# A change to a kernel

A Trainium2 kernel in Tile. Each change is traced through the code before it is run; then its result is given, and at the end why.

## The inputs

From the reference program:

~~~python
D_MODEL = 1024
BATCH = 1
SEQ = 256
DEPTH = 2
CTX_LEN = 256
GRID_W = 64
EPS = 1e-6
ADA_CHUNKS = 9
D_FF = 2816
FFN_RESIDUAL_WEIGHT = 0.5
D_MIX = D_MODEL
MLA_HEADS = 8
NOPE_DIM = 64
ROPE_DIM = 32
AXIS_DIM = ROPE_DIM // 2
QK_HEAD_DIM = NOPE_DIM + ROPE_DIM
V_HEAD_DIM = 64
Q_LORA = 384
KV_LORA = 256
ATT_WIDTH = MLA_HEADS * V_HEAD_DIM
ROPE_BASE = 10000.0
Q_BLOCK = 128
SG_GROUPS = 4
SG_GROUP_DIM = 64
SG_WIDTH = SG_GROUPS * SG_GROUP_DIM
CHUNK = 128
CONV_WIDTH = 256
CONV_K = 3
OFF_KV = Q_LORA
OFF_KPE = OFF_KV + KV_LORA
OFF_SG = OFF_KPE + ROPE_DIM
OFF_CONV = OFF_SG + 2 * SG_WIDTH
MIX_IN_DIM = OFF_CONV + 3 * CONV_WIDTH
kernel_name = 'hybrid_mla_sgu_shortconv_macaron_dit'
_drawn_inputs = setup_inputs
def setup_inputs(seed: int = 0) -> dict:
    key = jax.random.key(seed)
    ks = iter(jax.random.split(key, 40))
    def nrm(shape, scale):
        return jax.random.normal(next(ks), shape, jnp.float32) * scale
    def gain(shape):
        return 1.0 + nrm(shape, 0.02)
    L, D = DEPTH, D_MODEL
    return {
        'x': nrm((BATCH, SEQ, D), 1.0),
        'c': nrm((BATCH, D), 1.0),
        'ctx': nrm((BATCH, CTX_LEN, D), 1.0),
        'c_ctx': nrm((D,), 1.0),
        'w_ada': nrm((L, D, ADA_CHUNKS * D), 0.5 * D ** -0.5),
        'b_ada': nrm((L, ADA_CHUNKS * D), 0.02),
        'g_ffn1': gain((L, D)),
        'w_ffn1_in': nrm((L, D, 2 * D_FF), D ** -0.5),
        'w_ffn1_out': nrm((L, D_FF, D), D_FF ** -0.5),
        'g_mix': gain((L, D)),
        'w_mix_in': nrm((L, D, MIX_IN_DIM), D ** -0.5),
        'g_q_lat': gain((L, Q_LORA)),
        'w_q_up': nrm((L, Q_LORA, MLA_HEADS * QK_HEAD_DIM), Q_LORA ** -0.5),
        'g_kv_lat': gain((L, KV_LORA)),
        'w_kv_up': nrm((L, KV_LORA, MLA_HEADS * (NOPE_DIM + V_HEAD_DIM)), KV_LORA ** -0.5),
        'g_q_head': gain((L, QK_HEAD_DIM)),
        'g_k_head': gain((L, QK_HEAD_DIM)),
        'g_sgu': gain((L, SG_GROUPS, SG_GROUP_DIM)),
        'w_spatial': nrm((L, SG_GROUPS, CHUNK, CHUNK), CHUNK ** -0.5),
        'b_spatial': 1.0 + nrm((L, SG_GROUPS, CHUNK), 0.02),
        'w_conv': nrm((L, CONV_K, CONV_WIDTH), CONV_K ** -0.5),
        'g_out': gain((L, D_MIX)),
        'w_mix_out': nrm((L, D_MIX, D), D_MIX ** -0.5),
        'g_ffn2': gain((L, D)),
        'w_ffn2_in': nrm((L, D, 2 * D_FF), D ** -0.5),
        'w_ffn2_out': nrm((L, D_FF, D), D_FF ** -0.5),
    }
def setup_inputs(seed=0):
    import zlib
    import numpy as np
    out = dict(_drawn_inputs(seed))
    spreads = {}
    factors = {'g_ffn1': 8.0,
     'g_mix': 5.738,
     'g_q_lat': 8.0,
     'g_kv_lat': 8.0,
     'g_q_head': 8.0,
     'g_k_head': 8.0,
     'g_sgu': 64.0,
     'b_spatial': 64.0,
     'g_out': 26.887,
     'g_ffn2': 8.0}
    for name, (base, spread) in spreads.items():
        noise = np.random.default_rng([zlib.crc32(name.encode()), seed]).standard_normal(out[name].shape)
        drawn = base * np.exp(spread * noise) if base else spread * noise
        out[name] = __import__('jax').numpy.asarray(drawn.astype(out[name].dtype))
    for name, factor in factors.items():
        out[name] = (out[name] * factor).astype(out[name].dtype)
    return out
~~~

## The kernel

This version passes the check below. Parts that the changes do not touch are left out, as marked.

~~~python
from contextlib import ExitStack
import concourse.bass as bass
import concourse.tile as tile
from concourse import mybir
from concourse._compat import with_exitstack
from concourse.masks import make_identity
F32 = mybir.dt.float32
F32R = mybir.dt.float32r
AF = mybir.ActivationFunctionType
ALU = mybir.AluOpType
AX = mybir.AxisListType
PSUM = bass.MemoryType.PSUM
L = 2
D = 1024
DK = 8
NLAT = 256
NTOK = 512
DFF = 2816
NPAIR = 22
EPS = 1e-6
H = 8
NOPE = 64
ROPE = 32
QK = 96
VD = 64
QL = 384
KVL = 256
QSCALE = QK ** -0.5
LAT = slice(0, 256)
CTX = slice(256, 512)
RAWB = 6
RAWN = 1024
SUBB = 5
SUBN = 1024
VECS = [("b_ada", 72), ("g_ffn1", 8), ("g_mix", 8), ("g_ffn2", 8), ("g_q_lat", 3), ("g_kv_lat", 2),
        ("g_out", 8), ("w_conv", 6), ("gqn", 1), ("gkn", 1), ("b_sp", 4)]
VOFF = {}
# ... lines 38 to 41 left out
NVEC = _o
ROWS = [("gq_pe", 32), ("gq_pp", 32), ("gk_pe", 32), ("gk_pp", 32), ("g_sgu", 256)]
ROFF = {}
# ... lines 45 to 48 left out
NROW = _o
SPARE = "spare"
class Weights:
# ... lines 52 to 54 left out
        self.subs = []
# ... lines 56 to 78 left out
    def pump(self, preps=None):
        nc = self.nc
        go = True
        left = preps if preps is not None else (0 if self.hold else 1 << 30)
        while go:
            go = False
            while self.dma_i < len(self.raws) and self.dma_i < self.raw_pref + RAWB:
                raw = self.raws[self.dma_i]
                t = self.pool.tile([128, RAWN], F32, tag="raw", name="raw", bufs=RAWB)
                nc.sync.dma_start(out=t[:, 0:raw["n"]], in_=raw["ap"])
                self.raw_t[self.dma_i] = t
                self.dma_i += 1
                go = True
            while left > 0 and self.prep_i < len(self.subs) and self.prep_i < self.sub_pref + SUBB:
                if self.subs[self.prep_i] is None:
                    self.sub_t[self.prep_i] = self._parts(F32)
                    self.prep_i += 1
                    left -= 1
                    continue
                r, (off, n, gains) = self.subs[self.prep_i]
                if r >= self.dma_i:
                    break
                left -= 1
                eng = nc.gpsimd if self.low == "g" or (self.low == "a" and self.prep_i % 2) else nc.vector
                t = self.raw_t[r]
                hi, lo = self._parts()
                step = n // len(gains)
                for i, g in enumerate(gains):
                    a, b = i * step, (i + 1) * step
                    src = t[:, off + a:off + b]
                    if g is None:
                        nc.scalar.activation(hi[:, a:b], src, AF.Copy)
                        eng.tensor_tensor(lo[:, a:b], src, hi[:, a:b].bitcast(F32), ALU.subtract)
                    else:
                        nc.scalar.activation(hi[:, a:b], src, AF.Copy, scale=g())
                        nc.vector.scalar_tensor_tensor(
                            lo[:, a:b], src, g(), hi[:, a:b].bitcast(F32), ALU.mult, ALU.subtract)
                self.sub_t[self.prep_i] = (hi, lo)
                self.prep_i += 1
                self.raw_left[r] -= 1
                if self.raw_left[r] == 0:
                    self._raw_done(r)
                go = True
    def _parts(self, dt=F32R):
        return [self.pool.tile([128, SUBN], dt, tag=t, name=t, bufs=SUBB) for t in ("whi", "wlo")]
    def _raw_done(self, r):
        self.raw_fin[r] = True
        while self.raw_pref < len(self.raws) and self.raw_fin[self.raw_pref]:
            self.raw_pref += 1
    def take(self):
        self.pump()
        i = self.use_i
        self.use_i += 1
        if i not in self.sub_t:
            self.pump(i + 1 - self.prep_i)
        assert i in self.sub_t, f"weight {i} of {len(self.subs)} is not prepared"
        hi, lo = self.sub_t.pop(i)
        return i, hi, lo
    def done(self, i):
        self.sub_fin[i] = True
        while self.sub_pref < len(self.subs) and self.sub_fin[self.sub_pref]:
            self.sub_pref += 1
        self.pump()
    def take_raw(self):
        self.pump()
        r = self.adas[self.ada_i]
        self.ada_i += 1
        assert r in self.raw_t, f"raw {r} is not loaded"
        return r, self.raw_t[r]
    def done_raw(self, r):
        self._raw_done(r)
        self.pump()
@with_exitstack
def hybrid_trunk_kernel(ctx: ExitStack, tc: tile.TileContext, io: dict, out: bass.AP):
    nc = tc.nc
    PE, ACT, DVE, SP = nc.tensor, nc.scalar, nc.vector, nc.sync
    cp = ctx.enter_context(tc.tile_pool(name="const", bufs=1))
    wp = ctx.enter_context(tc.tile_pool(name="w", bufs=1))
    hp = ctx.enter_context(tc.tile_pool(name="h", bufs=1))
    xp = ctx.enter_context(tc.tile_pool(name="x", bufs=1))
    tp = ctx.enter_context(tc.tile_pool(name="t", bufs=1))
    ps = ctx.enter_context(tc.tile_pool(name="ps", bufs=1, space=PSUM))
    ident = cp.tile([128, 128], F32, name="ident")
    ones = cp.tile([128, 128], F32, name="ones")
    epsc = cp.tile([128, 1], F32, name="epsc")
    scr = cp.tile([128, 1], F32, name="scr")
    cs = cp.tile([128, DK, 32], F32, name="cs")
    craw = cp.tile([128, DK, 2], F32, name="craw")
    vec = cp.tile([128, L, NVEC], F32, name="vec")
    trig = cp.tile([128, 2, 2, 32], F32, name="trig")
    mods = cp.tile([128, L, 9, DK, 2], F32, name="mods")
    amod = cp.tile([128, L, 3, DK, 2], F32, name="amod")
    qtab = cp.tile([128, 2, 2, 32], F32, name="qtab")
    ktab = cp.tile([128, 2, 2, 32], F32, name="ktab")
    gqk = cp.tile([128, 1], F32, name="gqk")
    h = hp.tile([128, DK, NTOK], F32, name="h")
    def vcol(l, name, j=0, n=1):
        o, _ = VOFF[name]
        return vec[:, l, o + j:o + j + n]
    def rowv(l, name):
        o, n = ROFF[name]
        return st["row"][:, o:o + n]
    def mm_bank():
        return ps.tile([128, 512], F32, tag="mm", name="mm", bufs=6)
    def tr_bank():
        return mm_bank()
    def sm_bank():
        return ps.tile([128, 512], F32, tag="sm", name="sm", bufs=2)
    def temp(n, tag, bufs=2, dt=F32):
        return tp.tile([128, n], dt, tag=tag, name=tag, bufs=bufs)
    def new_scratch():
        t = tp.tile([128, 4, 256], F32, tag="scratch", name="scratch", bufs=1)
        st["scr"], st["scr_u"], st["scr_d"] = t, 0, 0
        return t
    def scr_u():
        st["scr_u"] ^= 1
        return st["scr"][:, st["scr_u"]]
    def scr_d():
        st["scr_d"] ^= 1
        return st["scr"][:, 2 + st["scr_d"]]
    def preload(func):
        ACT.activation(scr, ones[:, 0:1], func)
    st = {}
    def wspec(ap, n, subs, gains=None):
        off, out_ = 0, []
        for i, m in enumerate(subs):
            out_.append({"ap": ap[:, off:off + m], "n": m, "subs": [(0, m, [None] if gains is None else gains[i])]})
            off += m
        assert off == n
        return out_
    jobs = []
    def job(fn, specs=(), ada=False, lead=2):
        flat = []
        for x in specs:
            flat += x if isinstance(x, list) else [x]
        jobs.append((fn, flat, ada, lead))
    pend = []
    def ada_tile(l, c, t):
        half, part = divmod(t, 4)
        def fn(W):
            r, raw = W.take_raw()
            if part == 0:
                st["ada"] = new_scratch()
            acc = st["ada"][:, :, :].rearrange("p (s q) n -> p s (q n)", s=2)
            for kk in range(2):
                k = 2 * part + kk
                src = raw[:, 512 * kk:512 * kk + 512]
                for s in range(2):
                    cv = cs[:, k, s:s + 1]
                    if k == 0:
                        DVE.tensor_scalar(acc[:, s], src, cv, None, ALU.mult)
                    else:
                        DVE.scalar_tensor_tensor(acc[:, s], src, cv, acc[:, s], ALU.mult, ALU.add)
            W.done_raw(r)
            if part == 3:
                a = st["ada"]
                pend.append([2, lambda: ada_sum(l, c, half, a)])
        return fn
    def ada_sum(l, c, half, acc):
        bank = sm_bank()
        for g in range(4):
            PE.matmul(bank[32 * g:32 * g + 32, 0:256], lhsT=ones[:, 0:32], rhs=acc[:, g], start=True, stop=True,
                      skip_group_check=True)
        sb = temp(512, "sa", 2)
        ACT.activation(sb[:, 0:256], bank[:, 0:256], AF.Copy)
        pend.append([1, lambda: ada_finish(l, c, half, sb)])
    def ada_finish(l, c, half, sb):
        trb = sm_bank()
        for e in range(2):
            PE.transpose(trb[:, 128 * e:128 * e + 128], sb[:, 128 * e:128 * e + 128], ident)
        v = trb[:, 0:256].rearrange("p (e s q m) -> p s q e m", e=2, s=2, q=2)[:, :, :, :, 0]
        ks = slice(4 * half, 4 * half + 4)
        m = mods[:, l, c, ks]
        o, _ = VOFF["b_ada"]
        bias = vec[:, l, o + 8 * c + 4 * half:o + 8 * c + 4 * half + 4].rearrange("p (q e) -> p q e", q=2)
        bias = bias.unsqueeze(1).broadcast_to([128, 2, 2, 2])
        DVE.tensor_tensor(m.rearrange("p (q e) s -> p s q e", q=2), v, bias, ALU.add)
        if c in (1, 4, 7):
            i = c // 3
            g = vcol(l, ("g_ffn1", "g_mix", "g_ffn2")[i], 4 * half, 4).unsqueeze(2).broadcast_to([128, 4, 2])
            DVE.scalar_tensor_tensor(amod[:, l, i, ks], m, 1.0, g, ALU.add, ALU.mult)
        if c in (2, 8):
            DVE.tensor_scalar(m, m, 0.5, None, ALU.mult)
    def ada_spec(l, c, t):
        return {"ap": io["w_ada"][9 * l + c - 2, :, 1024 * t:1024 * t + 1024], "n": 1024, "subs": []}
    ada_queue = []
    def ada_job(lead=4):
        if ada_queue:
            l, c, t = ada_queue.pop(0)
            job(ada_tile(l, c, t), [ada_spec(l, c, t)], ada=True, lead=lead)
    def stats(acc, sl, n):
        fin = stats_a(acc, sl, n)
        return fin()
    def stats_a(acc, sl, n):
        bank = sm_bank()
        nt = (sl.stop - sl.start) // 128
        for i in range(nt):
            PE.matmul(bank[:, i:i + 1], lhsT=acc[:, sl.start + 128 * i:sl.start + 128 * i + 128],
                      rhs=ones[:, 0:1], start=True, stop=True)
        m = temp(2, "st_m", 4)
        r = temp(2, "st_r", 4)
        DVE.tensor_scalar(m, bank[:, 0:nt], 1.0 / n, EPS, ALU.mult, ALU.add)
        ACT.activation(m, m, AF.Sqrt)
        def fin():
            DVE.reciprocal(r, m)
            dg = scr_d()
            for i in range(nt):
                DVE.tensor_scalar(dg[:, 128 * i:128 * i + 128], ident, r[:, i:i + 1], None, ALU.mult)
            return dg
        return fin
    def bcast(dg):
        bank = sm_bank()
        PE.matmul(bank[:, 0:256], lhsT=ones, rhs=dg, start=True, stop=True)
        return bank
    def split_norm(src, dst_h, dst_l, rb, a, b=None, eng=None):
        eng = eng or DVE
        u = scr_u()
        DVE.scalar_tensor_tensor(u, src, a, rb, ALU.mult, ALU.mult)
        if b is None:
            ACT.activation(dst_h, u, AF.Copy)
            return lambda: eng.tensor_tensor(dst_l, u, dst_h.bitcast(F32), ALU.subtract)
        ACT.activation(dst_h, u, AF.Identity, bias=b)
        return lambda: eng.scalar_tensor_tensor(dst_l, u, b, dst_h.bitcast(F32), ALU.add, ALU.subtract)
    st["xh"] = xp.tile([128, DK, NTOK], F32R, name="xh")
    st["xl"] = xp.tile([128, DK, NTOK], F32R, name="xl")
    def mod_chunk(l, i, k, half, rb):
        s = 0 if half is LAT else 1
        return split_norm(h[:, k, half], st["xh"][:, k, half], st["xl"][:, k, half], rb,
                          amod[:, l, i, k, s:s + 1], mods[:, l, 3 * i, k, s:s + 1])
    def staggered(makers):
        last = None
        for m in makers:
            nxt = m()
            if last:
                last()
            last = nxt
            yield
        last()
        yield
    def mm3(bank, wh, wl, xh, xl, first, last):
        PE.matmul(bank, lhsT=wh, rhs=xh, start=first, stop=False)
        PE.matmul(bank, lhsT=wh, rhs=xl, start=False, stop=False)
        PE.matmul(bank, lhsT=wl, rhs=xh, start=False, stop=last)
    def mm3x(bank, xh, xl, wh, wl, first, last):
        PE.matmul(bank, lhsT=xh, rhs=wh, start=first, stop=False)
        PE.matmul(bank, lhsT=xh, rhs=wl, start=False, stop=False)
        PE.matmul(bank, lhsT=xl, rhs=wh, start=False, stop=last)
    def resid(l, gc, j, bank, half, first, last_use=False):
        s = 0 if half is LAT else 1
        w = slice(0, 256)
        src = bank[:, half] if bank.shape[1] == 512 and not isinstance(bank, tuple) else bank
        DVE.scalar_tensor_tensor(h[:, j, half], src, mods[:, l, gc, j, s:s + 1], h[:, j, half], ALU.mult, ALU.add)
        if last_use:
            return
        acc = st["acc"]
        if first:
            ACT.activation(acc[:, half], h[:, j, half], AF.Square)
        else:
            sq = temp(256, "sq", 2)
            ACT.activation(sq, h[:, j, half], AF.Square)
            DVE.tensor_tensor(acc[:, half], acc[:, half], sq, ALU.add)
    def new_acc():
        st["acc"] = tp.tile([128, NTOK], F32, tag="acc", name="acc", bufs=1)
    def chain(l, i, half):
        fin = stats_a(st["acc"], half, D)
        yield
        dg = fin()
        yield
        rb = bcast(dg)[:, 0:256]
        yield
        yield from staggered([lambda k=k: mod_chunk(l, i, k, half, rb) for k in range(DK)])
    def step(gen, n=1):
        for _ in range(n):
            if next(gen, "end") == "end":
                return
    def finish(gen):
        for _ in gen:
            pass
    def ffn(l, which, ntok, tail, first=None):
# ... lines 358 to 360 left out
        def in_spec(m):
            return wspec(wi[l, m], 2048, [1024, 1024])
        def half_mm(bank, sub, sl):
            _, wh, wl = sub
            for k in range(DK):
                mm3(bank[:, sl], wh[:, 128 * k:128 * k + 128], wl[:, 128 * k:128 * k + 128],
                    st["xh"][:, k, sl], st["xl"][:, k, sl], k == 0, k == DK - 1)
        def evac(m, ba, bb):
            n = ntok
            sa = temp(512, "sa", 2)
            ACT.activation(sa[:, 0:n], ba[:, 0:n], AF.Silu)
            DVE.tensor_tensor(sa[:, 0:n], sa[:, 0:n], bb[:, 0:n], ALU.mult)
            ACT.activation(st["gh"][:, m, 0:n], sa[:, 0:n], AF.Copy)
            DVE.tensor_tensor(st["gl"][:, m, 0:n], sa[:, 0:n], st["gh"][:, m, 0:n].bitcast(F32), ALU.subtract)
        def start(W):
            st["gpool"] = ExitStack()
            gp = st["gpool"].enter_context(tc.tile_pool(name=f"g{l}{which}", bufs=1))
            st["gh"] = gp.tile([128, NPAIR, ntok], F32R, name="gh")
            st["gl"] = gp.tile([128, NPAIR, ntok], F32R, name="gl")
        job(start)
        def first_two(W):
            c, cc = st.pop("lat_chain"), st.pop("ctx_chain")
            a0, b0, a1 = W.take(), W.take(), W.take()
            banks = [mm_bank() for _ in range(4)]
            def kmm(ks, sl):
                for k in ks:
                    for bank, (_, wh, wl) in zip(banks, (a0, b0, a1)):
                        mm3(bank[:, sl], wh[:, 128 * k:128 * k + 128], wl[:, 128 * k:128 * k + 128],
                            st["xh"][:, k, sl], st["xl"][:, k, sl], k == 0, k == DK - 1)
            step(c, 2)
            kmm((0, 1), LAT)
            step(cc)
            step(c)
            step(cc)
            step(c)
            kmm((2, 3), LAT)
            step(cc)
            preload(AF.Silu)
            finish(c)
            kmm((4, 5, 6, 7), LAT)
            W.pump(1)
            step(cc, 2)
            b1 = W.take()
            half_mm(banks[3], b1, LAT)
            finish(cc)
            W.hold = False
            half_mm(banks[0], a0, CTX)
            W.done(a0[0])
            half_mm(banks[1], b0, CTX)
            evac(0, banks[0], banks[1])
            W.done(b0[0])
            half_mm(banks[2], a1, CTX)
            W.done(a1[0])
            half_mm(banks[3], b1, CTX)
            evac(1, banks[2], banks[3])
            W.done(b1[0])
            W.low = "v"
        def first_one(W):
            c = st.pop("lat_chain")
            a0, b0 = W.take(), W.take()
            ba, bb = mm_bank(), mm_bank()
            preload(AF.Silu)
            sl = slice(0, ntok)
            step(c)
            for k in range(DK):
                step(c)
                for bank, (_, wh, wl) in ((ba, a0), (bb, b0)):
                    mm3(bank[:, sl], wh[:, 128 * k:128 * k + 128], wl[:, 128 * k:128 * k + 128],
                        st["xh"][:, k, sl], st["xl"][:, k, sl], k == 0, k == DK - 1)
            finish(c)
            W.hold = False
            evac(0, ba, bb)
            W.done(a0[0])
            W.done(b0[0])
            W.low = "a"
        def pair_a(W):
            st["ba"] = mm_bank()
            a = W.take()
            half_mm(st["ba"], a, slice(0, ntok))
            W.done(a[0])
        def pair_b(m):
            def fn(W):
                ba, bb = st["ba"], mm_bank()
                b = W.take()
                half_mm(bb, b, slice(0, ntok))
                W.done(b[0])
                evac(m, ba, bb)
            return fn
        if first is not None:
# ... lines 450 to 462 left out
        def out_spec(j):
            return wspec(wo[l, j], 2816, [1024, 1024, 768])
        def out_mm(bank, sub, k0, nk, sl, dst=None):
            _, wh, wl = sub
            dst = sl if dst is None else dst
            for kk in range(nk):
                k = k0 + kk
                mm3(bank[:, dst], wh[:, 128 * kk:128 * kk + 128], wl[:, 128 * kk:128 * kk + 128],
                    st["gh"][:, k, sl], st["gl"][:, k, sl], k == 0, k == NPAIR - 1)
# ... lines 472 to 491 left out
        def out_last(W):
# ... lines 493 to 497 left out
            parts = ((0, 8), (8, 8), (16, 6))
            for s, (k0, nk) in zip(subs, parts):
                out_mm(bl, s, k0, nk, LAT)
            resid(l, gc, j, bl, LAT, False)
            def work(i):
                out_mm(bc, subs[i], *parts[i], CTX)
                W.done(subs[i][0])
            tail(W, work, lambda: resid(l, gc, j, bc, CTX, False))
        for j in range(DK - 1 if both else DK):
            for i in range(3):
# ... lines 508 to 512 left out
        def end(W):
            st.pop("gpool").close()
        job(end)
    def boundary(l, i):
        def tail(W, work, res_ctx):
            new_scratch()
            c = chain(l, i, LAT)
            work(0)
            step(c)
            W.pump(1)
            step(c)
            work(1)
            step(c)
            W.pump(1)
            step(c, 2)
            work(2)
            res_ctx()
            W.pump(1)
            st["lat_chain"] = c
            st["ctx_chain"] = chain(l, i, CTX)
        return tail
    def mixing(l):
        full = l == 0
        nq = 4 if full else 2
        NQ = nq * 128
        P = {}
        def open_pools(W):
            P["es"] = ExitStack()
            P["per"] = P["es"].enter_context(tc.tile_pool(name=f"per{l}", bufs=1))
            P["es1"] = ExitStack()
            P["p1"] = P["es1"].enter_context(tc.tile_pool(name=f"pa{l}", bufs=1))
            per, p1 = P["per"], P["p1"]
            P["q_tok"] = per.tile([128, nq, H, QK], F32, name="q_tok")
            P["k_tok"] = per.tile([128, 4, H, QK], F32, name="k_tok")
            P["v"] = per.tile([128, 4, 512], F32, name="v")
            P["rqs"] = per.tile([128, nq, H], F32, name="rqs")
            st["row"] = per.tile([128, NROW], F32, name="row")
            SP.dma_start(out=st["row"], in_=io["row"][:, l])
            P["kvh"] = per.tile([128, 2, NTOK], F32R, name="kvh")
            P["kvl"] = per.tile([128, 2, NTOK], F32R, name="kvl")
            P["qlh"] = p1.tile([128, 3, NQ], F32R, name="qlh")
            P["qll"] = p1.tile([128, 3, NQ], F32R, name="qll")
            P["ltn"] = P["k_tok"][:, :, :, :].rearrange("p t h d -> p (t h d)")
            P["nltn"] = 0
            P["kpe"] = p1.tile([128, 4, ROPE], F32, name="kpe")
            P["guv"] = P["q_tok"][:, :, :, :].rearrange("p t h d -> p (t h d)")[:, 0:512 * nq] \
                .rearrange("p (t n) -> p t n", t=nq)
            P["vnh"] = p1.tile([128, nq, 256], F32R, name="vnh")
            P["vnl"] = p1.tile([128, nq, 256], F32R, name="vnl")
            P["stok"] = P["guv"][:, :, 0:256]
            P["cvo"] = p1.tile([128, 2, NQ], F32, name="cvo")
        job(open_pools)
        def mt(n, tag, bufs=2):
            return P["p1"].tile([128, n], F32, tag=tag, name=tag, bufs=bufs)
        def tok_part(banks, subs, k0, n, tiles, W=None):
            for (i, wh, wl), nk in subs:
                for kk in range(nk):
                    k = k0 + kk
                    c = slice(n * kk, n * kk + n)
                    for bk, t in zip(banks, tiles):
                        ts_ = slice(128 * t, 128 * t + 128)
                        mm3x(bk[:, 0:n], st["xh"][:, k, ts_], st["xl"][:, k, ts_], wh[:, c], wl[:, c],
                             k == 0, k == DK - 1)
                k0 += nk
                if W is not None:
                    W.done(i)
        def tok_mm(subs, n, tiles, release, W):
            banks = [mm_bank() for _ in tiles]
            tok_part(banks, subs, 0, n, tiles, W if release else None)
            return banks
        def rstd_of(ssq, n, w, tag):
            m = temp(w, tag + "m", 2)
            r = temp(w, tag + "r", 2)
            DVE.tensor_scalar(m, ssq, 1.0 / n, EPS, ALU.mult, ALU.add)
            ACT.activation(m, m, AF.Sqrt)
            DVE.reciprocal(r, m)
            return r
        def lat_evac(banks, n, name, kpe_tiles=None):
            ssq = temp(2, "ssq", 2)
            for i, bk in enumerate(banks):
                jk = temp(512, "sa", 2)
                ACT.activation(jk[:, 0:n], bk[:, 0:n], AF.Square, accum_out=ssq[:, i:i + 1])
# ... lines 595 to 604 left out
        def lat_tr(names, nk, dh, dl, gain):
            src = sum([P.pop(n) for n in names], [])
            n = 128 * len(src)
            for k in range(nk):
                bk = tr_bank()
                for t, o in enumerate(src):
                    PE.transpose(bk[:, 128 * t:128 * t + 128], o[:, 128 * k:128 * k + 128], ident)
                g = vcol(l, gain, k)
                ACT.activation(dh[:, k], bk[:, 0:n], AF.Copy, scale=g)
                DVE.scalar_tensor_tensor(dl[:, k], bk[:, 0:n], g, dh[:, k].bitcast(F32), ALU.mult, ALU.subtract)
        def kv_tr():
            lat_tr(("kvn0", "kvn1"), 2, P["kvh"], P["kvl"], "g_kv_lat")
        def q_tr():
            lat_tr(("qn0", "qn1")[0:nq // 2], 3, P["qlh"], P["qll"], "g_q_lat")
        kv_spec = [wspec(io["w_kv"][l][:, 0:1728], 1728, [864, 864]), wspec(io["w_kv"][l][:, 1728:2304], 576, [576])]
        q_spec = [wspec(io["w_q"][l][:, 0:1536], 1536, [768, 768]), wspec(io["w_q"][l][:, 1536:3072], 1536, [768, 768])]
        def kv_lat(W):
            c, cc = st.pop("lat_chain"), st.pop("ctx_chain")
            P["kvs"] = list(zip([W.take(), W.take(), W.take()], (3, 3, 2)))
            step(c, 3)
            b = [mm_bank(), mm_bank()]
            tok_part(b, P["kvs"][0:1], 0, 288, (0, 1))
            step(cc)
            step(c)
            step(cc)
            step(c, 1)
            tok_part(b, P["kvs"][1:2], 3, 288, (0, 1))
            step(cc)
            finish(c)
            tok_part(b, P["kvs"][2:3], 6, 288, (0, 1))
            W.pump(2)
            step(cc, 3)
            qs = P["qs"] = [(W.take(), 2) for _ in range(2)]
            qb = P["qb"] = [mm_bank(), mm_bank()]
            tok_part(qb, qs, 0, 384, (0, 1))
            finish(cc)
            W.hold = False
            lat_evac(b, 256, "kvn0", (0, 1))
        job(kv_lat, kv_spec + q_spec[0:1])
        def kv_ctx(W):
            b = tok_mm(P["kvs"], 288, (2, 3), True, W)
            lat_evac(b, 256, "kvn1", (2, 3))
            q2 = [(W.take(), 2) for _ in range(2)]
            P["qs"] += q2
            tok_part(P["qb"], q2, 4, 384, (0, 1))
            lat_evac(P["qb"], 384, "qn0")
            if not full:
                for (i, _, _), _ in P["qs"]:
                    W.done(i)
                preload(AF.Gelu_apprx_tanh)
        job(kv_ctx, q_spec[1:2])
        if full:
            def q_ctx(W):
                b = tok_mm(P["qs"], 384, (2, 3), True, W)
                lat_evac(b, 384, "qn1")
                kv_tr()
                preload(AF.Gelu_apprx_tanh)
            job(q_ctx)
        def k_prep(W):
# ... lines 664 to 670 left out
            P["pss"] = per_t = P["per"].tile([128, 4], F32, name="pss")
# ... lines 672 to 674 left out
            kr = P["kr"] = P["p1"].tile([128, 4, ROPE], F32, name="kr")
# ... lines 676 to 686 left out
        uv_spec = [wspec(io["w_uv"][l][:, 2048 * i:2048 * i + 2048], 2048, [1024, 1024]) for i in range(2)]
        def uv_evac(banks, tiles):
            for bk, t in zip(banks, tiles):
                ACT.activation(P["guv"][:, t], bk, AF.Gelu_apprx_tanh)
        def v_norm(tiles):
            for t in tiles:
                v = P["guv"][:, t, 256:512]
# ... lines 694 to 705 left out
        def uv_lat(W):
            P["uvs"] = [(W.take(), 2) for _ in range(4)]
            b = tok_mm(P["uvs"], 512, (0, 1), not full, W)
            uv_evac(b, (0, 1))
            if not full:
                kv_tr()
                q_tr()
                preload(AF.Sqrt)
                v_norm((0, 1))
        job(uv_lat, uv_spec)
        if full:
            def uv_ctx(W):
                b = tok_mm(P["uvs"], 512, (2, 3), True, W)
                uv_evac(b, (2, 3))
                q_tr()
                preload(AF.Sqrt)
                v_norm((0, 1, 2, 3))
            job(uv_ctx)
        def conv_block(i):
            blk, kind = divmod(i, 3)
            def fn(W):
# ... lines 727 to 737 left out
                elif kind == 1:
                    z = P["z"] = P["p1"].tile([128, 2, 258], F32, tag="z", name="z", bufs=1)
# ... lines 740 to 786 left out
        def y_sg(W):
            yh, yl = st["xh"], st["xl"]
            for c in range(2):
                bk = tr_bank()
                for t in range(nq):
                    PE.transpose(bk[:, 128 * t:128 * t + 128], P["stok"][:, t, 128 * c:128 * c + 128], ident)
                g = vcol(l, "g_out", 4 + c)
                ACT.activation(yh[:, 4 + c, 0:NQ], bk[:, 0:NQ], AF.Copy, scale=g)
                DVE.scalar_tensor_tensor(yl[:, 4 + c, 0:NQ], bk[:, 0:NQ], g, yh[:, 4 + c, 0:NQ].bitcast(F32),
                                         ALU.mult, ALU.subtract)
        def halves():
            return (LAT, CTX) if full else (LAT,)
        def y_cv_stats(W):
            new_scratch()
            P["cdg"] = [stats(P["cacc"], s, 256) for s in halves()]
        def y_cv(W):
            yh, yl = st["xh"], st["xl"]
            for s, dg in zip(halves(), P["cdg"]):
                rb = bcast(dg)
                finish(staggered([lambda c=c: split_norm(P["cvo"][:, c, s], yh[:, 6 + c, s], yl[:, 6 + c, s],
                                                         rb[:, 0:256], vcol(l, "g_out", 6 + c), eng=nc.gpsimd if c else None)
                                  for c in range(2)]))
# ... lines 809 to 811 left out
        def k_up(W):
# ... lines 813 to 815 left out
            for t in range(4):
# ... lines 817 to 827 left out
                ACT.activation(m, m, AF.Sqrt, bias=epsc)
                def fin(t=t, bk=bk, m=m, r=r):
                    DVE.reciprocal(r, m)
                    kt = P["k_tok"][:, t]
                    rb = r[:, :].unsqueeze(2)
                    DVE.tensor_tensor(kt[:, :, 0:NOPE], bk[:, :].rearrange("p (h d) -> p h d", h=H),
                                      rb.broadcast_to([128, H, NOPE]), ALU.mult)
                    nc.gpsimd.tensor_tensor(kt[:, :, NOPE:QK], P["kr"][:, t].unsqueeze(1).broadcast_to([128, H, ROPE]),
                                            rb.broadcast_to([128, H, ROPE]), ALU.mult)
# ... lines 837 to 850 left out
                def evac(t=t, bk=bk):
                    if t % 2:
                        DVE.tensor_copy(P["v"][:, t], bk)
                    else:
                        ACT.activation(P["v"][:, t], bk, AF.Copy)
# ... lines 856 to 858 left out
        def q_up(W):
            subs = [W.take() for _ in range(3)]
            last = None
            for t in range(nq):
# ... lines 863 to 884 left out
                G = nc.gpsimd
# ... lines 886 to 895 left out
                else:
                    G.tensor_tensor(pe, pe, rowv(l, "gq_pe").unsqueeze(1).broadcast_to([128, H, ROPE]), ALU.mult)
                def fin(t=t, m=m, r=r):
                    DVE.reciprocal(r, m)
                    DVE.tensor_scalar(P["rqs"][:, t], r, QSCALE, None, ALU.mult)
# ... lines 901 to 910 left out
        def close_p1(W):
            P.pop("es1").close()
            P["es2"] = ExitStack()
            P["p2"] = P["es2"].enter_context(tc.tile_pool(name=f"pb{l}", bufs=1))
            P["at"] = P["p2"].tile([128, 4, NQ], F32, name="at")
            new_acc()
            P["aacc"] = st["acc"][:, 0:NQ]
        job(close_p1)
        def A(n):
            p2 = P["p2"]
            res, highs, lows = [], [], []
            for nm, src, nt in (("q", P["q_tok"], nq), ("k", P["k_tok"], 4)):
# ... lines 923 to 926 left out
                th = p2.tile([128, 512], F32R, tag=nm + "Th", name=nm + "Th", bufs=2)
                tl = p2.tile([128, 512], F32R, tag=nm + "Tl", name=nm + "Tl", bufs=2)
# ... lines 929 to 940 left out
        def B(n, lows):
# ... lines 942 to 959 left out
            def bias(s):
                DVE.scalar_tensor_tensor(nb[:, s:s + 2], mx[:, s:s + 2], -1.0, P["rqs"][:, s:s + 2, n],
                                         ALU.mult, ALU.mult)
# ... lines 963 to 969 left out
            def exps(s):
                nk = 512 if s == 0 else 256
                for i in range(2):
                    p = p2.tile([128, nk], F32, tag=f"p{s}{i}", name=f"p{s}", bufs=2)
                    ACT.activation(p, views[s][i], AF.Exp, bias=nb[:, s + i:s + i + 1],
                                   scale=P["rqs"][:, s + i, n:n + 1], accum_out=sm[:, s + i:s + i + 1])
                    probs.append(p)
            def norm(s):
                nk = 512 if s == 0 else 256
                DVE.reciprocal(rs[:, s:s + 2], sm[:, s:s + 2])
                for i in range(2):
                    nc.gpsimd.tensor_tensor(probs[s + i], probs[s + i], rs[:, s + i:s + i + 1].broadcast_to([128, nk]),
                                            ALU.mult)
# ... lines 983 to 988 left out
        def C(n):
# ... lines 990 to 992 left out
            for gi, (s, k0) in enumerate(groups):
# ... lines 994 to 999 left out
                if n % 3 < 2:
                    ph = P["p2"].tile([128, 512], F32, tag=f"pt{n % 3}{gi}", name="pt", bufs=1)
# ... lines 1002 to 1020 left out
            def evac():
                DVE.tensor_copy(P["at"][:, j, qs], bk[:, 0:256])
            def squares():
                if j == 0:
                    ACT.activation(P["aacc"][:, qs], P["at"][:, 0, qs], AF.Square)
                else:
                    sq = temp(256, "sq", 2)
                    ACT.activation(sq, P["at"][:, j, qs], AF.Square)
                    nc.gpsimd.tensor_tensor(P["aacc"][:, qs], P["aacc"][:, qs], sq, ALU.add)
            return evac, squares
        def att(i):
            def fn(W):
# ... lines 1033 to 1074 left out
                if i == H + 3:
                    if full:
                        P["late"][0].extend(Dv((i - 5) // 2, 2, sm_bank()))
                    for f in P.pop("late")[0]:
                        f()
                    W.done(P.pop("spare")[0])
            return fn
        def mo_spec(j):
            return [wspec(io["w_mo"][l, j], 1024, [1024])]
        def mo_mm(bank, sub, ks, sl, first, last):
            _, wh, wl = sub
            for k in ks:
                mm3(bank[:, sl], wh[:, 128 * k:128 * k + 128], wl[:, 128 * k:128 * k + 128],
                    st["xh"][:, k, sl], st["xl"][:, k, sl], first and k == ks[0], last and k == ks[-1])
        SC, AT = (4, 5, 6, 7), (0, 1, 2, 3)
        sl = slice(0, NQ)
        def mo_begin():
            j = len(P["mo"]) - 1
            P["mob"].append(mm_bank())
            mo_mm(P["mob"][j], P["mo"][j], SC, sl, True, False)
        P["mob"], P["mo"] = [], []
        for i in range(H + 4):
            job(att(i), vu_spec + [SPARE] if i == 0 else mo_spec(i - H - 1) if i > H else [])
        def mo_head(W):
            yh, yl = st["xh"], st["xl"]
            subs, banks = P["mo"], P["mob"]
            new_scratch()
            dgs = [stats(P["aacc"], s, 512) for s in halves()]
            rbs = [bcast(dg) for dg in dgs]
            finish(staggered([lambda c=c, s=s, rb=rb: split_norm(
                P["at"][:, c, s], yh[:, c, s], yl[:, c, s], rb[:, 0:256], vcol(l, "g_out", c), eng=nc.gpsimd if c % 2 else None)
                for c in range(4) for s, rb in zip(halves(), rbs)]))
            new_acc()
            for j in range(3):
                W.hold = False
                mo_mm(banks[j], subs[j], AT, sl, False, True)
                W.done(subs[j][0])
                for s in halves():
                    resid(l, 5, j, banks[j], s, j == 0)
        job(mo_head)
        def mo_block(j):
            def fn(W):
                s = W.take()
                bank = mm_bank()
                mo_mm(bank, s, SC + AT, sl, True, True)
                W.done(s[0])
                for hf in halves():
                    resid(l, 5, j, bank, hf, False)
            return fn
        for j in range(3, 6):
            job(mo_block(j), mo_spec(j))
        def mo_last(W):
            subs = [W.take(), W.take()]
            W.hold = True
            W.low = "g"
            for s, j in zip(subs, (6, 7)):
                bl = mm_bank()
                mo_mm(bl, s, SC + AT, LAT, True, True)
                resid(l, 5, j, bl, LAT, False)
            if full:
                bc = [mm_bank(), mm_bank()]
                def work(i):
                    if i == 0:
                        mo_mm(bc[0], subs[0], SC + AT, CTX, True, True)
                        W.done(subs[0][0])
                        resid(l, 5, 6, bc[0], CTX, False)
                    elif i == 1:
                        mo_mm(bc[1], subs[1], SC, CTX, True, False)
                    else:
                        mo_mm(bc[1], subs[1], AT, CTX, False, True)
                        W.done(subs[1][0])
                boundary(l, 2)(W, work, lambda: resid(l, 5, 7, bc[1], CTX, False))
            else:
                W.done(subs[0][0])
                W.done(subs[1][0])
                new_scratch()
                c = chain(l, 2, LAT)
                step(c, 3)
                st["lat_chain"] = c
            P.pop("es2").close()
            P.pop("es").close()
        job(mo_last, mo_spec(6) + mo_spec(7))
    def ada0_spec(j):
        return [{"ap": io["w_ada0"][j][:, 1024 * i:1024 * i + 1024], "n": 1024, "subs": []} for i in range(2)]
    def init(W):
# ... lines 1160 to 1162 left out
        SP.dma_start(out=vec, in_=io["vec"])
        W.hold = True
        W.pump()
        DVE.memset(ones, 1.0)
        make_identity(nc, ident)
        DVE.memset(cs, 0.0)
# ... lines 1169 to 1174 left out
        acc = st["acc"]
        new_scratch()
        with tc.tile_pool(name="ini", bufs=1) as ip:
            sq = ip.tile([128, DK, 512], F32, name="sqi")
# ... lines 1179 to 1182 left out
        bank = mm_bank()
        for i in range(40):
            PE.matmul(bank[:, 128 * (i % 4):128 * (i % 4) + 128], lhsT=ones, rhs=ones, start=True, stop=True)
        bank = sm_bank()
# ... lines 1187 to 1207 left out
        def ada0(W, j):
            bank = sm_bank()
            for rnd in range(2):
                r, raw = W.take_raw()
                rv = raw[:, :].rearrange("p (k n) -> p k n", k=4)
                for g in range(4):
                    PE.matmul(bank[32 * g:32 * g + 32, 0:256], lhsT=cs[:, 4 * rnd + g, :], rhs=rv[:, g, :],
                              start=(rnd == 0), stop=(rnd == 1), skip_group_check=True)
                W.done_raw(r)
            sb = temp(512, "sa", 2)[:, 0:256]
            ACT.activation(sb, bank[:, 0:256], AF.Copy)
            return sb
        def ada0_fin(j, sb):
            trb = sm_bank()
            for e in range(2):
                PE.transpose(trb[:, 128 * e:128 * e + 128], sb[:, 128 * e:128 * e + 128], ident)
            v = trb[:, 0:256].rearrange("p (e g m) -> p e m g", e=2, g=4)
            m = mods[:, 0, 0:2, j]
            o, _ = VOFF["b_ada"]
            bias = vec[:, 0, o:o + 16].rearrange("p (c j) -> p c j", c=2)[:, :, j:j + 1].broadcast_to([128, 2, 2])
            DVE.tensor_reduce(m, v[:, :, 0:2, :], AX.X, ALU.add)
            DVE.tensor_tensor(m, m, bias, ALU.add)
            g = vcol(0, "g_ffn1", j).broadcast_to([128, 2])
            DVE.scalar_tensor_tensor(amod[:, 0, 0, j], mods[:, 0, 1, j], 1.0, g, ALU.add, ALU.mult)
# ... lines 1232 to 1240 left out
            def mm_k(i, k):
                _, wh, wl = subs[i]
                mm3(banks[i], wh[:, 128 * k:128 * k + 128], wl[:, 128 * k:128 * k + 128],
                    st["xh"][:, k], st["xl"][:, k], k == 0, k == DK - 1)
            def chunk(k):
                ada0_fin(k, sbs.pop(k))
                finish(staggered([lambda s=s: mod_chunk(0, 0, k, s, rbs[:, s]) for s in (LAT, CTX)]))
# ... lines 1248 to 1312 left out
    with tc.manual_schedule():
        W = Weights(nc, wp, raws)
        for fn, _, ada, _ in jobs:
# ... lines 1316 to 1325 left out
def _layout(i):
# ... lines 1327 to 1329 left out
    def cols(v):
        v = v.reshape(L, -1, 128)
        return np.transpose(v, (2, 0, 1))
    def blocks(w, n):
        a, kk, nn = w.shape
        return np.transpose(w.reshape(a, kk // 128, 128, nn // n, n), (0, 3, 2, 1, 4))
    def flat(w):
        a, kk, nn = w.shape
        return np.transpose(w.reshape(a, kk // 128, 128, nn), (0, 2, 1, 3)).reshape(a, 128, -1)
# ... lines 1339 to 1343 left out
    first = blocks(f["w_ada"][:, :, 0:2048], 128)[0].reshape(2, DK, 128, DK, 128)
# ... lines 1345 to 1374 left out
    def swap(g):
        return g.reshape(L, 2, 2, 8)[:, :, ::-1, :].reshape(L, ROPE)
# ... lines 1377 to 1384 left out
    sign = np.tile(np.repeat(np.array([-1.0, 1.0], np.float32), 8), 2)
# ... lines 1386 to 1388 left out
def kernel(**inputs):
# ... lines 1390 to 1396 left out
    for name, a in _layout(inputs).items():
        arrays[f"in_{name}"] = a
        aps[name] = nc.dram_tensor(f"in_{name}", a.shape, _mybir.dt.from_np(a.dtype), kind="ExternalInput").ap()
    out = nc.dram_tensor("out_0", (128, DK, NLAT), F32, kind="ExternalOutput").ap()
# ... lines 1401 to 1406 left out
~~~

## The check

Each version is built for the chip and then run in the instruction-level simulator with its race detector on. The run must end, and the outputs must be finite and agree with the reference within bounds. A version can fail by a data race, a semaphore race, a deadlock, NaN or inf, wrong values, a read of memory that it has not written, or a refusal by the build. The simulator fills memory that was never written with NaN and refuses most reads of bytes that still belong to an earlier tile. Tile gives a tile its slot at its first write; tiles of one tag take their slots in the order in which the code first writes them, while other ready work may be reordered; a deadlock over slots is found when the kernel is built.

## Change 1, to the kernel above

~~~diff
--- before.py
+++ after.py
@@ -266,11 +266,12 @@
         if ada_queue:
             l, c, t = ada_queue.pop(0)
             job(ada_tile(l, c, t), [ada_spec(l, c, t)], ada=True, lead=lead)
-    def stats(acc, sl, n):
-        fin = stats_a(acc, sl, n)
+    def stats(acc, sl, n, fills=0):
+        fin = stats_a(acc, sl, n, fills)
         return fin()
-    def stats_a(acc, sl, n):
+    def stats_a(acc, sl, n, fills=0):
         bank = sm_bank()
+        fill(bank, fills)
         nt = (sl.stop - sl.start) // 128
         for i in range(nt):
             PE.matmul(bank[:, i:i + 1], lhsT=acc[:, sl.start + 128 * i:sl.start + 128 * i + 128],
@@ -286,8 +287,12 @@
                 DVE.tensor_scalar(dg[:, 128 * i:128 * i + 128], ident, r[:, i:i + 1], None, ALU.mult)
             return dg
         return fin
-    def bcast(dg):
+    def fill(bank, n, c=384):
+        for _ in range(n):
+            PE.matmul(bank[:, c:c + 128], lhsT=ones, rhs=ones, start=True, stop=True, skip_group_check=True)
+    def bcast(dg, fills=0):
         bank = sm_bank()
+        fill(bank, fills)
         PE.matmul(bank[:, 0:256], lhsT=ones, rhs=dg, start=True, stop=True)
         return bank
     def split_norm(src, dst_h, dst_l, rb, a, b=None, eng=None):
@@ -339,12 +344,12 @@
             DVE.tensor_tensor(acc[:, half], acc[:, half], sq, ALU.add)
     def new_acc():
         st["acc"] = tp.tile([128, NTOK], F32, tag="acc", name="acc", bufs=1)
-    def chain(l, i, half):
-        fin = stats_a(st["acc"], half, D)
+    def chain(l, i, half, fills=(0, 0)):
+        fin = stats_a(st["acc"], half, D, fills[0])
         yield
         dg = fin()
         yield
-        rb = bcast(dg)[:, 0:256]
+        rb = bcast(dg, fills[1])[:, 0:256]
         yield
         yield from staggered([lambda k=k: mod_chunk(l, i, k, half, rb) for k in range(DK)])
     def step(gen, n=1):
@@ -382,18 +387,19 @@
             c, cc = st.pop("lat_chain"), st.pop("ctx_chain")
             a0, b0, a1 = W.take(), W.take(), W.take()
             banks = [mm_bank() for _ in range(4)]
-            def kmm(ks, sl):
+            def kmm(ks, sl, fills=0):
                 for k in ks:
+                    fill(banks[3], fills)
                     for bank, (_, wh, wl) in zip(banks, (a0, b0, a1)):
                         mm3(bank[:, sl], wh[:, 128 * k:128 * k + 128], wl[:, 128 * k:128 * k + 128],
                             st["xh"][:, k, sl], st["xl"][:, k, sl], k == 0, k == DK - 1)
             step(c, 2)
-            kmm((0, 1), LAT)
+            kmm((0, 1), LAT, 2)
             step(cc)
             step(c)
             step(cc)
             step(c)
-            kmm((2, 3), LAT)
+            kmm((2, 3), LAT, 1)
             step(cc)
             preload(AF.Silu)
             finish(c)
@@ -418,12 +424,13 @@
         def first_one(W):
             c = st.pop("lat_chain")
             a0, b0 = W.take(), W.take()
-            ba, bb = mm_bank(), mm_bank()
+            ba, bb, spare = mm_bank(), mm_bank(), mm_bank()
             preload(AF.Silu)
             sl = slice(0, ntok)
             step(c)
             for k in range(DK):
                 step(c)
+                fill(spare, 2)
                 for bank, (_, wh, wl) in ((ba, a0), (bb, b0)):
                     mm3(bank[:, sl], wh[:, 128 * k:128 * k + 128], wl[:, 128 * k:128 * k + 128],
                         st["xh"][:, k, sl], st["xl"][:, k, sl], k == 0, k == DK - 1)
@@ -516,7 +523,7 @@
     def boundary(l, i):
         def tail(W, work, res_ctx):
             new_scratch()
-            c = chain(l, i, LAT)
+            c = chain(l, i, LAT, (0, 3 if i == 2 else 0))
             work(0)
             step(c)
             W.pump(1)
@@ -564,11 +571,13 @@
         job(open_pools)
         def mt(n, tag, bufs=2):
             return P["p1"].tile([128, n], F32, tag=tag, name=tag, bufs=bufs)
-        def tok_part(banks, subs, k0, n, tiles, W=None):
+        def tok_part(banks, subs, k0, n, tiles, W=None, fills=None):
             for (i, wh, wl), nk in subs:
                 for kk in range(nk):
                     k = k0 + kk
                     c = slice(n * kk, n * kk + n)
+                    if fills:
+                        fill(*fills)
                     for bk, t in zip(banks, tiles):
                         ts_ = slice(128 * t, 128 * t + 128)
                         mm3x(bk[:, 0:n], st["xh"][:, k, ts_], st["xl"][:, k, ts_], wh[:, c], wl[:, c],
@@ -623,12 +632,13 @@
             P["kvs"] = list(zip([W.take(), W.take(), W.take()], (3, 3, 2)))
             step(c, 3)
             b = [mm_bank(), mm_bank()]
-            tok_part(b, P["kvs"][0:1], 0, 288, (0, 1))
+            spare = mm_bank()
+            tok_part(b, P["kvs"][0:1], 0, 288, (0, 1), fills=(spare, 3))
             step(cc)
             step(c)
             step(cc)
             step(c, 1)
-            tok_part(b, P["kvs"][1:2], 3, 288, (0, 1))
+            tok_part(b, P["kvs"][1:2], 3, 288, (0, 1), fills=(spare, 1))
             step(cc)
             finish(c)
             tok_part(b, P["kvs"][2:3], 6, 288, (0, 1))
@@ -1081,9 +1091,11 @@
             return fn
         def mo_spec(j):
             return [wspec(io["w_mo"][l, j], 1024, [1024])]
-        def mo_mm(bank, sub, ks, sl, first, last):
+        def mo_mm(bank, sub, ks, sl, first, last, fills=None):
             _, wh, wl = sub
             for k in ks:
+                if fills:
+                    fill(fills, 4 if k == ks[0] else 2)
                 mm3(bank[:, sl], wh[:, 128 * k:128 * k + 128], wl[:, 128 * k:128 * k + 128],
                     st["xh"][:, k, sl], st["xl"][:, k, sl], first and k == ks[0], last and k == ks[-1])
         SC, AT = (4, 5, 6, 7), (0, 1, 2, 3)
@@ -1099,15 +1111,16 @@
             yh, yl = st["xh"], st["xl"]
             subs, banks = P["mo"], P["mob"]
             new_scratch()
-            dgs = [stats(P["aacc"], s, 512) for s in halves()]
-            rbs = [bcast(dg) for dg in dgs]
+            dgs = [stats(P["aacc"], s, 512, 4) for s in halves()]
+            rbs = [bcast(dg, 3) for dg in dgs]
             finish(staggered([lambda c=c, s=s, rb=rb: split_norm(
                 P["at"][:, c, s], yh[:, c, s], yl[:, c, s], rb[:, 0:256], vcol(l, "g_out", c), eng=nc.gpsimd if c % 2 else None)
                 for c in range(4) for s, rb in zip(halves(), rbs)]))
             new_acc()
+            spare = mm_bank()
             for j in range(3):
                 W.hold = False
-                mo_mm(banks[j], subs[j], AT, sl, False, True)
+                mo_mm(banks[j], subs[j], AT, sl, False, True, spare if j == 0 else None)
                 W.done(subs[j][0])
                 for s in halves():
                     resid(l, 5, j, banks[j], s, j == 0)
@@ -1148,7 +1161,7 @@
                 W.done(subs[0][0])
                 W.done(subs[1][0])
                 new_scratch()
-                c = chain(l, 2, LAT)
+                c = chain(l, 2, LAT, (5, 5))
                 step(c, 3)
                 st["lat_chain"] = c
             P.pop("es2").close()
~~~

### Trace

1. The diff, hunk by hunk.
   - `stats`/`stats_a`: new `fills=0`; `fill(bank, fills)` after `sm_bank()` (tag `sm`, 2 slots).
   - `fill`: n matmuls ones × ones into `bank[:, 384:512]`. `bcast`: new `fills`, the same call on its `sm` bank.
   - `chain`: `fills=(0, 0)` handed to `stats_a` and `bcast`.
   - `kmm`: fills into `banks[3]`, 2 per k for k 0,1 and 1 per k for k 2,3.
   - `first_one`: a third `mm` tile `spare`, 2 fills per k.
   - `boundary`: 3 fills in the broadcast when `i == 2`.
   - `tok_part`: optional `fills` pair; `kv_lat`: `spare` mm tile, 3 per k, then 1 per k.
   - `mo_mm`: optional fill bank; `mo_head`: 4 in stats, 3 in bcast, a `spare` tile used for j = 0.
   - `mo_last`, second layer: `(5, 5)`.

2. Operands and names. `fill` is defined in the kernel body after `stats_a`, but `stats_a` is only called by jobs, which run under `tc.manual_schedule()` at the end, so the name is bound. `ones` is F32 [128,128], written by `DVE.memset(ones, 1.0)` in `init`, and jobs that fill come later and also depend on it by tile tracking. K = 128, M = 128, N = 128: output 128 partitions × 512 bytes at byte 1536 of a 2048-byte bank, ending exactly at 2048. fp32 operands in SBUF with PSUM output are legal for TensorE. `mo_mm(..., False, True, spare if j == 0 else None)` has seven positional arguments, matching the new signature; the calls in `mo_begin`, `mo_block` and `mo_last` keep six. `tok_mm` passes `W if release else None` sixth, so `fills` stays None.

3. Does a fill destroy an open accumulation? The Trainium skill's PSUM page states that a matmul with the first flag clears the written bits of the whole 2 KiB bank over the quadrants it writes. With 128 output partitions, every fill clears all four quadrants, so a fill placed in a bank with a half-done sum would make the next matmul overwrite. Each target has to be examined.

4. `stats_a`. A fresh bank receives fills at 384:512, then `bank[:, i:i + 1]` with `start=True, stop=True`, i = 0, 1 for a 256-token slice. Each is a single-matmul group. The fills come before, never between. DVE reads `bank[:, 0:nt]`, columns 0:2. Nothing of 384:512 is read. The same holds in `bcast`: fills, then one matmul on 0:256 with both flags, then `rb` reads of 0:256. Neither sum can be lost.

5. `kmm`. `banks` has four entries but `zip(banks, (a0, b0, a1))` stops at three, so `banks[3]` has no group open while k = 0, 1, 2, 3 run. Trip k = 0: two fills into `banks[3]`, then mm3 into banks 0, 1, 2 columns 0:256 with start. Trip k = 1: two more fills, then adds into banks 0..2, whose bits live in other banks. k = 3: one fill. k = 4..7: `fills=0`, an empty loop. Later `half_mm(banks[3], b1, LAT)` starts with k == 0 true, runs to k = 7, and only afterwards `half_mm(banks[3], b1, CTX)` starts over 256:512. That start overwrites the 128.0 values left at 384:512 rather than adding to them. `evac(1, ...)` reads after that. Stale fill data therefore does not reach the output.

6. `first_one` and `tok_part`. In `first_one`, each of eight trips puts two fills into `spare`, a different bank from `ba` and `bb`, whose groups stay open from k = 0 to 7. In `kv_lat`, sub 0 covers k = 0, 1, 2 with nine fills, sub 1 covers k = 3, 4, 5 with three, sub 2 none. `b[0]`, `b[1]` hold open sums throughout, yet `spare` is its own live tile, and each [128,512] F32 tile fills one bank. Two live tiles never share it.

7. `mo_head`. `banks[0]` holds the SC half already summed by `mo_begin` (start given, no stop). For j = 0, AT = 0..3: four fills, mm3, then 2, 2, 2 fills, all to `spare`. `first=False` means the sum of SC must keep its bits; the fills touch another bank. The stats and broadcast fills go to `sm` banks. The three `mob` banks survive.

8. Could the extra tiles exhaust the six `mm` slots? `kv_lat`: b 2 + spare 1 + qb 2 = 5; `kv_ctx` then asks for two more, 7 in all, but `lat_evac(b, ...)` at the end of `kv_lat` and the last fill of `spare` precede, so 3 of the 5 are free: 2 + 2 = 4 live. `first_one`: 3 live, then `pair_a` makes at most 4 after `evac`. `mo_head`: 3 `mob` + spare = 4; then `mo_block` banks follow releases by `resid`. `first_two` still uses 4, with `banks[3]` merely taking its slot earlier. The bodies of `att` and `out_last` are partly left out; the printed consumers (`late` run at H + 3, `resid` before the tail) finish before these points. No slot waits on a later instruction. The `sm` count is unchanged, since fills reuse tiles already requested.

9. Is anything unordered about tiles never read, `spare` in particular? Its only accessor is PE; the next owner's first write is again a PE matmul, and the TensorE page has matmuls complete in program order. All are full-array, so no row-tile case arises. First write to a recycled slot is now the fill, and it inherits the wait for the old tile's ACT or DVE reader. Within `sm` banks no fill follows a DVE read of the same tile, so an engine pair on one bank does not overlap.

10. Group checking: `skip_group_check=True` is on fills only; following groups open with `start=True` in banks where no group is pending, so nothing is refused there. `if fills:` on a tile in `mo_mm` relies on ordinary object truth; the value is a tile or None.

11. Weighing. No failing place emerged. The riskiest new access is the fill of `banks[3]` columns 384:512, inside the region later holding CTX sums; it is closed by `k == 0` as the start flag in `half_mm`, after the last fill. Next is the fill beside the open `mob` sum, closed by `spare = mm_bank()`. The forecast is that the outputs stay unchanged and the check is passed.

Verdict before the run: it passes the check (chance of passing: 94 in 100).

### Result

The version passed the check. It also gave the right result on a Trainium2 chip.

## Why change 1 passed

A near version read memory that it had not written, or went out of bounds:

~~~text
RuntimeError: Attempt to read data for psum tensor mm_3224 (id: 100) accessed memory that's potentially conflicting with
  - mm_2597 (line 182, id: 88)
~~~

From that version to this one:

~~~diff
--- before.py
+++ after.py
@@ -290,5 +290,5 @@
     def fill(bank, n, c=384):
         for _ in range(n):
-            PE.matmul(bank[:, c:c + 128], lhsT=ones, rhs=ones, start=False, stop=True, skip_group_check=True)
+            PE.matmul(bank[:, c:c + 128], lhsT=ones, rhs=ones, start=True, stop=True, skip_group_check=True)
     def bcast(dg, fills=0):
         bank = sm_bank()
@@ -425,5 +425,5 @@
             c = st.pop("lat_chain")
             a0, b0 = W.take(), W.take()
-            ba, bb = mm_bank(), mm_bank()
+            ba, bb, spare = mm_bank(), mm_bank(), mm_bank()
             preload(AF.Silu)
             sl = slice(0, ntok)
@@ -431,5 +431,5 @@
             for k in range(DK):
                 step(c)
-                fill(bb, 2)
+                fill(spare, 2)
                 for bank, (_, wh, wl) in ((ba, a0), (bb, b0)):
                     mm3(bank[:, sl], wh[:, 128 * k:128 * k + 128], wl[:, 128 * k:128 * k + 128],
@@ -572,10 +572,11 @@
         def mt(n, tag, bufs=2):
             return P["p1"].tile([128, n], F32, tag=tag, name=tag, bufs=bufs)
-        def tok_part(banks, subs, k0, n, tiles, W=None, fills=0):
+        def tok_part(banks, subs, k0, n, tiles, W=None, fills=None):
             for (i, wh, wl), nk in subs:
                 for kk in range(nk):
                     k = k0 + kk
                     c = slice(n * kk, n * kk + n)
-                    fill(banks[0], fills)
+                    if fills:
+                        fill(*fills)
                     for bk, t in zip(banks, tiles):
                         ts_ = slice(128 * t, 128 * t + 128)
@@ -632,10 +633,11 @@
             step(c, 3)
             b = [mm_bank(), mm_bank()]
-            tok_part(b, P["kvs"][0:1], 0, 288, (0, 1), fills=3)
+            spare = mm_bank()
+            tok_part(b, P["kvs"][0:1], 0, 288, (0, 1), fills=(spare, 3))
             step(cc)
             step(c)
             step(cc)
             step(c, 1)
-            tok_part(b, P["kvs"][1:2], 3, 288, (0, 1), fills=1)
+            tok_part(b, P["kvs"][1:2], 3, 288, (0, 1), fills=(spare, 1))
             step(cc)
             finish(c)
~~~

The place most easily broken is `fill`. It is now the first write into tiles such as `spare` and `banks[3]`, whose slots may hold an earlier tile's bytes. The line that keeps it right is `start=True` in `fill`. By the Trainium skill's PSUM page, a matmul with the first flag overwrites, while one without it adds wherever a written bit is set, so it takes in the old data.

The near version had `start=False` there. Its message says a read for `mm_3224` touched memory conflicting with `mm_2597`, an earlier tile of the same tag. That fits a fill accumulating into a recycled bank. The message does not name the site: likely one of the mm banks filled before their own first start, such as `fill(banks[0], fills)` or `fill(bb, 2)`.

`start=True` has its own price. On the same page it clears the bits of the whole 2 KiB bank over the quadrants written, here all four. `ba`, `bb` and both banks of `b` hold open sums over several k, so fills inside them would lose partial sums. The move to `spare = mm_bank()` keeps them out. `banks[3]` is safe because `zip(banks, (a0, b0, a1))` leaves it idle until its `half_mm` starts at `k == 0`. In `stats_a` and `bcast` the fills come before single-matmul groups.

The trace in hindsight. The forecast was right. Steps 3, 5, 6 and 7 decided it: they show that no fill lands in a bank with an open sum, and their counts recompute (nine and three fills in `kv_lat`, ten for j = 0 in `mo_head`). The other half of the cause is missing: step 9 says the first write to a recycled slot "is now the fill", but never asks whether that fill reads the old bytes, which `start=True` prevents. Step 10 is false where it says that `skip_group_check=True` "is on fills only": the printed matmuls of `ada_sum` and `ada0` carry it too, though the verdict does not turn on that. Step 8 rests partly on the left-out bodies of `att` and `out_last`, as does step 9's "All are full-array" for later owners of `mm` slots. The pass settles the build's slot question for this version, and the chip run agreed with the right result.

To carry over. When dummy matmuls are added to PSUM banks, check both sides of the start flag: without it the first write to a recycled bank accumulates onto an earlier tile's data wherever a written bit is set, and with it every open sum in that bank and its quadrants loses its written bits.
